# A change to a kernel

A Trainium2 kernel in Tile. Each change is traced through the code before it is run; then its result is given, and at the end why.

## The inputs

From the reference program:

~~~python
D_MODEL = 2048
BATCH = 1
SEQ = 256
DEPTH = 1
A_HEADS = 4
A_DK = 256
A_DV = 512
B_HEADS = 16
B_DK = 128
B_DV = 128
CONV_K = 5
CHUNK = 64
N_BRANCH = 2
D_FF = -(-8 * D_MODEL // (3 * 256)) * 256
EPS = 1e-6
ADA_SCALE = 0.5
A_QK = A_HEADS * A_DK
A_V = A_HEADS * A_DV
B_QKV = 2 * B_HEADS * B_DK + B_HEADS * B_DV
B_V = B_HEADS * B_DV
IN_SIZES = (
    A_QK,
    A_QK,
    A_V,
    A_V,
    2 * A_HEADS,
    2 * A_HEADS,
    B_QKV,
    B_V,
    2 * B_HEADS,
    2 * B_HEADS,
    N_BRANCH * D_MODEL,
)
IN_SPLITS = tuple(int(s) for s in np.cumsum(IN_SIZES)[:-1])
D_IN = int(sum(IN_SIZES))
kernel_name = 'hybrid_mlstm_gdn_bidir_block'
_drawn_inputs = setup_inputs
def setup_inputs(seed: int = 0) -> dict:
    key = jax.random.key(seed)
    ks = jax.random.split(key, 24)
    f32 = jnp.float32
    nrm = lambda k, shape, s: jax.random.normal(k, shape, f32) * s
    gain = lambda k, shape: 1.0 + 0.02 * jax.random.normal(k, shape, f32)
    dt = jnp.exp(jax.random.uniform(ks[10], (DEPTH, 2, B_HEADS), f32, np.log(1e-3), np.log(1e-1)))
    return {
        'x': nrm(ks[0], (BATCH, SEQ, D_MODEL), 1.0),
        'c': nrm(ks[1], (BATCH, D_MODEL), 1.0),
        'ada_w': nrm(ks[2], (DEPTH, D_MODEL, 6 * D_MODEL), ADA_SCALE * D_MODEL ** -0.5),
        'ada_b': nrm(ks[3], (DEPTH, 6 * D_MODEL), 0.02),
        'norm_mix_w': gain(ks[4], (DEPTH, D_MODEL)),
        'w_in': nrm(ks[5], (DEPTH, D_MODEL, D_IN), D_MODEL ** -0.5),
        'mlstm_b_i': nrm(ks[6], (DEPTH, 2, A_HEADS), 0.1),
        'mlstm_b_f': jnp.linspace(3.0, 6.0, A_HEADS, dtype=f32) + nrm(ks[7], (DEPTH, 2, A_HEADS), 0.1),
        'mlstm_norm_w': gain(ks[8], (DEPTH, A_V)),
        'gdn_conv_w': nrm(ks[9], (DEPTH, CONV_K, B_QKV), CONV_K ** -0.5),
        'gdn_A_log': jnp.log(jax.random.uniform(ks[11], (DEPTH, 2, B_HEADS), f32, 1.0, 16.0)),
        'gdn_dt_bias': dt + jnp.log(-jnp.expm1(-dt)),
        'gdn_norm_w': gain(ks[12], (DEPTH, B_V)),
        'w_branch_a': nrm(ks[13], (DEPTH, A_V, D_MODEL), A_V ** -0.5),
        'w_branch_b': nrm(ks[14], (DEPTH, B_V, D_MODEL), B_V ** -0.5),
        'w_out': nrm(ks[15], (DEPTH, D_MODEL, D_MODEL), D_MODEL ** -0.5),
        'norm_ffn_w': gain(ks[16], (DEPTH, D_MODEL)),
        'w_gate_up': nrm(ks[17], (DEPTH, D_MODEL, 2 * D_FF), D_MODEL ** -0.5),
        'w_down': nrm(ks[18], (DEPTH, D_FF, D_MODEL), D_FF ** -0.5),
        'norm_final_w': gain(ks[19], (D_MODEL,)),
    }
def setup_inputs(seed=0):
    import zlib
    import numpy as np
    out = dict(_drawn_inputs(seed))
    spreads = {}
    factors = {'norm_mix_w': 8.0,
     'mlstm_b_i': 8.0,
     'mlstm_norm_w': 8.0,
     'gdn_A_log': 3.093,
     'gdn_norm_w': 8.0,
     'norm_ffn_w': 8.0,
     'norm_final_w': 2.913}
    for name, (base, spread) in spreads.items():
        noise = np.random.default_rng([zlib.crc32(name.encode()), seed]).standard_normal(out[name].shape)
        drawn = base * np.exp(spread * noise) if base else spread * noise
        out[name] = __import__('jax').numpy.asarray(drawn.astype(out[name].dtype))
    for name, factor in factors.items():
        out[name] = (out[name] * factor).astype(out[name].dtype)
    return out
~~~

## The kernel

This version passes the check below. Parts that the changes do not touch are left out, as marked.

~~~python
from contextlib import ExitStack
import numpy as np
import concourse.bass as bass
import concourse.tile as tile
from concourse import mybir
from concourse._compat import with_exitstack
F32 = mybir.dt.float32
F32R = mybir.dt.float32r
AF = mybir.ActivationFunctionType
ALU = mybir.AluOpType
PSUM = bass.MemoryType.PSUM
P = 128
T = 256
D = 2048
KB = D // P
EPS = 1e-6
NH_A, DK_A, DV_A = 4, 256, 512
NH_B, DK_B = 16, 128
FF = 5632
FB = FF // P
KD = 11
GRP = 4
N0 = 4 + 3 * GRP
PK_ADAB = 0
PK_NMIX = 96
PK_NFFN = 112
PK_MNW = 128
PK_GNW = 144
PK_CONV = 160
PK_GB = 400
PK_ALOG = 401
PK_N = 402
CS_D = 0
CS_ID = 128
CS_SGN = 384
CS_OWN = 385
CS_NEXT = 389
CS_HALF = 393
CS_EVEN = 395
CS_ODD = 396
CS_N = 397
@with_exitstack
def hybrid_block(ctx: ExitStack, tc: tile.TileContext, xr, nfr, crow, pk_d, cst_d, ada2, ada4, win0, winb, wint, wba, wbb, wo, wgu, wd, out, dbg=None):
    nc = tc.nc
    V, S, G, PE = nc.vector, nc.scalar, nc.gpsimd, nc.tensor
    def pool(stack, name, bufs=1, **kw):
        return stack.enter_context(tc.tile_pool(name=name, bufs=bufs, **kw))
    cp = pool(ctx, "cp")
    st = pool(ctx, "st")
    acc_ps = pool(ctx, "acc_ps", 4, space=PSUM)
# ... lines 51 to 54 left out
    def big(p, dt, name):
        return p.tile([P, KB, T], dt, tag="b16", name=name)
    def tok(x, kk, t):
        if x is hh or x is hl:
            return x[:, kk // 2, t, kk % 2]
        return x[:, kk, t * P : (t + 1) * P]
    def both(x, kk):
        return x[:, kk // 2, :, kk % 2]
    def turns(a):
        return a.rearrange("p (a b) -> p b a", a=2)
    def order(ins, yes=True):
        return tc.keep_in_program_order(ins) if yes else ins
    def gps(name):
        return g_ps.tile([P, 512], F32, tag="g", name=name)
    row_c = crp.tile([P, D + 2], F32, name="crow")
    pk = cp.tile([P, PK_N], F32, name="pk")
    cst = cp.tile([P, CS_N], F32, name="cst")
    cp.tile([P, 20], F32, name="edge")
    c1 = st.tile([1, D], F32, tag="raw", bufs=3, name="c1")
# ... lines 74 to 78 left out
    ones = cp.tile([P, P], F32, name="ones")
    V.memset(ones, 1.0)
    ones1 = ones[:, 0:1]
    epsc = cp.tile([P, 1], F32, name="epsc")
    V.memset(epsc, EPS)
    mod = cp.tile([P, 96], F32, name="mod")
    V.memset(row_c[:, D:], 1.0)
    def c_row(g):
        pc_ = acc_ps.tile([P, 512], F32, tag="acc", name=f"crow{g}")
        order(PE.matmul(pc_, ones[0:1], c1[:, g * 512 : (g + 1) * 512], start=True, stop=True))
        order(S.activation(row_c[:, g * 512 : (g + 1) * 512], pc_, AF.Silu))
    def ada_part(part, row_c):
        c0 = part * KB
        for b in range(KB):
            raw = st.tile([P, D], F32, tag="raw", bufs=3, name=f"ada{part}_{b}")
            nc.sync.dma_start(raw, ada4[part - 2, b])
            V.scalar_tensor_tensor(raw, raw, 1.0, row_c[:, :D], ALU.mult, ALU.mult, accum_out=mod[:, c0 + b : c0 + b + 1])
            yield True
        V.tensor_tensor(mod[:, c0 : c0 + KB], mod[:, c0 : c0 + KB], pk[:, PK_ADAB + c0 : PK_ADAB + c0 + KB], ALU.add)
        yield True
    background = []
    count, every = [0], [0]
    def sums(n=1):
        while n and background:
            if next(background[0], None):
                n -= 1
            else:
                background.pop(0)
    def pump():
        count[0] += 1
        if every[0] and count[0] % every[0] == 0:
            sums()
    def fjob(name, src, done):
        ps = acc_ps.tile([P, 512], F32, tag="acc", name=f"acc_{name}")
        o = ps[:, :T]
        raw = st.tile([P, KB, P], F32, tag="raw", bufs=3, name=f"raw_{name}")
        nc.sync.dma_start(raw, src)
        for k0 in range(0, KB, 8):
            wh = st.tile([P, 8, P], F32R, tag="wh", bufs=3, name=f"wh_{name}_{k0}")
            wl = st.tile([P, 8, P], F32R, tag="wl", bufs=3, name=f"wl_{name}_{k0}")
            S.activation(wh, raw[:, k0 : k0 + 8], AF.Copy)
            V.tensor_tensor(wl, raw[:, k0 : k0 + 8], wh.bitcast(F32), ALU.subtract)
            for k in range(8):
                for i, x in enumerate((hh, hl)):
                    PE.matmul(o, wh[:, k], both(x, k0 + k).rearrange("p a b -> p b a"), start=k0 + k + i == 0, stop=False)
            for k in range(8):
                PE.matmul(o, wl[:, k], both(hh, k0 + k).rearrange("p a b -> p b a"), start=False, stop=k0 + k == KB - 1)
            if k0:
                pump()
                done(o.rearrange("p (b a) -> p a b", a=2))
            yield True
    def tjob(name, chunks, xh, xl, done, early=0, by_token=None, steps=1):
        raws = {}
        def halves(u, k0):
            if u not in raws:
                raws[u] = st.tile([P, 4, 512], F32, tag="raw", bufs=3, name=f"raw_{name}_{u}")
                nc.sync.dma_start(raws[u], chunks[u])
            wh = st.tile([P, 2, 512], F32R, tag="wh", bufs=3, name=f"wh_{name}_{u}_{k0}")
            wl = st.tile([P, 2, 512], F32R, tag="wl", bufs=3, name=f"wl_{name}_{u}_{k0}")
            order(S.activation(wh, raws[u][:, k0 : k0 + 2], AF.Copy), early)
            order(V.tensor_tensor(wl, raws[u][:, k0 : k0 + 2], wh.bitcast(F32), ALU.subtract), early)
            return wh, wl
        todo = [(u, k0) for u in range(len(chunks)) for k0 in (0, 2)]
        made = []
        for i, q in enumerate(todo[:early]):
            made.append(halves(*q))
            if steps > 1 or i == early - 1:
                yield True
        ps = [acc_ps.tile([P, 512], F32, tag="acc", name=f"acc_{name}_{t}") for t in range(2)]
        last = 4 * len(chunks) - 1
        if by_token:
            todo = todo[:-2]
        for n, (u, k0) in enumerate(todo):
            wh, wl = made.pop(0) if made else halves(u, k0)
            kt = [(4 * u + k0 + k, k, t) for k in range(2) for t in range(2)]
            for kk, k, t in kt:
                order(PE.matmul(ps[t], tok(xh, kk, t), turns(wh[:, k]), start=kk == 0, stop=False), early and steps > 1)
                PE.matmul(ps[t], tok(xl, kk, t), turns(wh[:, k]), start=False, stop=False)
            for kk, k, t in kt:
                PE.matmul(ps[t], tok(xh, kk, t), turns(wl[:, k]), start=False, stop=kk == last)
            if k0:
                pump()
                if u == len(chunks) - 1:
                    done(ps)
            yield True
            if early and steps > 1:
                if n + early < len(todo):
                    made.append(halves(*todo[n + early]))
                yield True
        if by_token:
            w = [halves(len(chunks) - 1, k0) for k0 in (0, 2)]
            by_token()
            for t in range(2):
                for k in range(4):
                    kk = last - 3 + k
                    wh = turns(w[k // 2][0][:, k % 2])
                    PE.matmul(ps[t], tok(xh, kk, t), wh, start=False, stop=False)
                    PE.matmul(ps[t], tok(xl, kk, t), wh, start=False, stop=False)
                for k in range(4):
                    kk = last - 3 + k
                    PE.matmul(ps[t], tok(xh, kk, t), turns(w[k // 2][1][:, k % 2]), start=False, stop=kk == last)
                done(t, ps[t])
                yield True
    def run(job):
        for _ in job:
            pass
    fills = []
    def fill(n=1):
        while n and fills:
            if next(fills[0], None):
                n -= 1
            else:
                fills.pop(0)
    def split(hi, lo, v):
        S.activation(hi, v, AF.Copy)
        V.tensor_tensor(lo, v, hi.bitcast(F32), ALU.subtract)
    bT = cp.tile([P, 2, 32], F32, name="bT")
    eT = cp.tile([P, 2, 2, 8], F32, name="eT")
    mT = cp.tile([P, 2, 2, 8], F32, name="mT")
    alpha_d = tc.dram_tile([2, NH_B, T], F32, name="alpha_d")
    mal_d = tc.dram_tile([2, NH_A, T], F32, name="mal_d")
    kq_d = [tc.dram_tile([4, P, T], F32, name=f"kq_d{h}") for h in range(NH_A)]
    v_d = [tc.dram_tile([P, 2, 512], F32, name=f"v_d{h}") for h in range(NH_A)]
    o_d = [tc.dram_tile([P, 2, 512], F32, name=f"o_d{h}") for h in range(NH_A)]
    ma_d = [tc.dram_tile([P, 2, 512], F32, name=f"ma_d{g}") for g in range(4)]
    mb_d = [tc.dram_tile([P, 2, 512], F32, name=f"mb_d{g}") for g in range(4)]
    ob_d = [tc.dram_tile([4, P, T], F32, name=f"ob_d{g}") for g in range(4)]
    inst_d = [tc.dram_tile([64, 32, 32], F32, name=f"inst_d{g}") for g in range(NH_B // GRP)]
    inv_d = [tc.dram_tile([32, 4, 16, 32], F32, name=f"inv_d{g}") for g in range(NH_B // GRP)]
    hh, hl = (bigA.tile([P, KB // 2, 2, 2, P], F32R, tag="b16", name=n) for n in ("hh", "hl"))
    evp = pool(sa, "evp", side="right")
    fr = pool(sx, "fr", side="right")
    Dm = cst[:, CS_D : CS_D + 384]
    heads, parts = {}, {}
    npad = [0]
    NB = 6
    NP_ = 4
    pads = []
    for i in range(NP_):
        pd = fr.tile([P, T + 4], F32, name=f"pad{i}")
        G.memset(pd, 0.0)
        pads.append(pd)
    def decay_load(h):
        al = parts[h][2]
        G.memset(al[:, :, 0:8], 0.0)
        G.dma_start(al[:, :, 8:], alpha_d[:, h].partition_broadcast(P))
    def gdn_conv(h, j, ps):
        if j == 0:
            al = fr.tile([P, 2, T + 8], F32, tag="al", bufs=2, name=f"al{h}")
            kq = fr.tile([P, 2, T], F32, tag="kq", bufs=2, name=f"kq{h}")
            vf = fr.tile([P, T], F32, tag="vf", bufs=2, name=f"vf{h}")
            parts[h] = (kq, vf, al)
            if ps is not None:
                decay_load(h)
        kq, vf, al = parts[h]
        cb = (16 + h, h, 32 + h)[j]
        w = [pk[:, PK_CONV + 5 * cb + i : PK_CONV + 5 * cb + i + 1] for i in range(5)]
        pd = pads[npad[0] % NP_]
        npad[0] += 1
        if ps is not None:
            S.activation(pd[:, 2 : T + 2].rearrange("p (a b) -> p a b", a=2), ps, AF.Copy)
        cv = fr.tile([P, T], F32, tag="cv", bufs=2, name=f"cv{h}_{j}")
        S.activation(cv, pd[:, 2 : T + 2], AF.Copy, scale=w[2])
        for i in (0, 1, 3, 4):
            V.scalar_tensor_tensor(cv, pd[:, i : i + T], w[i], cv, ALU.mult, ALU.add)
        S.activation(kq[:, j] if j < 2 else vf, cv, AF.Silu)
        if ps is None:
            evict(3 * h + j + 1 + NP_)
    szs = {}
    def keep(dst, fn, name):
        def done(ps):
            ev = evp.tile([P, 2, 512], F32, tag="ev", bufs=2, name=f"ev_{name}")
            for t in range(2):
                S.activation(ev[:, t], ps[t], fn)
            S.dma_start(dst, ev)
        return done
    def keep_f(dst, name):
        def done(ps):
            ev = evp.tile([P, T], F32, tag="evf", bufs=2, name=f"ev_{name}")
            S.activation(ev.rearrange("p (a b) -> p a b", a=2), ps, AF.Copy)
            S.dma_start(dst, ev)
        return done
    def z_job(g, early=0):
        def done(ps):
            szs[g] = evp.tile([P, 2, 512], F32, tag="sz", bufs=1, name=f"sz{g}")
            for t in range(2):
                S.activation(szs[g][:, t], ps[t], AF.Silu)
        return tjob(f"z{g}", [wint[g, u] for u in range(4)], hh, hl, done, early)
    def b_job(h, j):
        return fjob(f"b{h}_{j}", winb[3 * (h - GRP) + j], lambda ps: gdn_conv(h, j, ps))
    def a_qk(h, j):
        return fjob(f"a{h}_{j}", winb[36 + 4 * h + j], keep_f(kq_d[h][j], f"a{h}_{j}"))
    def a_vo(i, h):
        return tjob(
            f"{'vo'[i]}{h}", [wint[4 + 4 * i + h, u] for u in range(4)], hh, hl,
            keep((v_d, o_d)[i][h], (AF.Copy, AF.Sigmoid)[i], f"{'vo'[i]}{h}"),
        )
    def m_job(i, g):
        return tjob(
            f"m{'ab'[i]}{g}", [wint[12 + 4 * i + g, u] for u in range(4)], hh, hl,
            keep((ma_d, mb_d)[i][g], AF.Sigmoid, f"m{'ab'[i]}{g}"),
        )
    rest = [a_vo(0, h) for h in range(NH_A)]
    for i in range(4):
        rest += [m_job(1, i), a_vo(1, i)] + [a_qk(i, j) for j in range(4) if i or j == 3] + [m_job(0, i)]
    def evict(o):
        if o <= 3 * GRP:
            S.activation(pads[(o - 1) % NP_][:, 2 : T + 2], first[o], AF.Copy)
    def gates(w0, zz, first):
        evict(1)
        order(V.tensor_scalar(zz, first[0], pk[:, PK_GB : PK_GB + 1], sgn, ALU.add, ALU.mult))
        for o in range(2, NP_ + 1):
            evict(o)
        u = w0.tile([P, T], F32, name="u")
        S.activation(u, zz, AF.Abs)
        S.activation(u, u, AF.Exp, scale=-1.0)
        ea = w0.tile([P, 1], F32, name="ea")
        order(S.activation(ea, pk[:, PK_ALOG : PK_ALOG + 1], AF.Exp))
        tr = w0.tile([P, 2, T], F32, name="tr")
        G.memset(tr, 0.0)
        S.activation(tr[0:32, 0], zz[0:32], AF.Sigmoid)
        yield
        gdn_conv(0, 0, None)
        yield
        den = w0.tile([P, T], F32, name="gden")
        V.tensor_scalar(den, u, 2.0, None, ALU.add)
        V.reciprocal(den, den)
        V.tensor_tensor(u, u, den, ALU.mult)
        yield
        gdn_conv(0, 1, None)
        yield
        s2 = w0.tile([P, T], F32, name="s2")
        V.tensor_tensor(s2, u, u, ALU.mult)
        poly = w0.tile([P, T], F32, name="poly")
        V.tensor_scalar(poly, s2, 2.0 / 17, None, ALU.mult)
        for c in (15, 13, 11, 9):
            V.scalar_tensor_tensor(poly, poly, 2.0 / c, s2, ALU.add, ALU.mult)
        yield
        gdn_conv(0, 2, None)
        yield
        for c in (7, 5, 3):
            V.scalar_tensor_tensor(poly, poly, 2.0 / c, s2, ALU.add, ALU.mult)
        V.scalar_tensor_tensor(poly, poly, 2.0, u, ALU.add, ALU.mult)
        sp = w0.tile([P, T], F32, name="sp")
# ... lines 323 to 329 left out
        mm = w0.tile([P, 2, T + 1], F32, name="mm")
        G.memset(mm[64:72], 0.0)
        R = slice(64, 72)
        V.tensor_tensor_scan(mm[R, 0, 1:], fi[R], zz[R], 0.0, ALU.add, ALU.max)
        V.tensor_tensor_scan(mm[R, 1, 0:T][:, ::-1], fi[R, ::-1], zz[R, ::-1], 0.0, ALU.add, ALU.max)
        ex = w0.tile([P, 2, 3, T], F32, name="ex")
        for v, (cur, prev) in enumerate(((mm[R, 0, 1:], mm[R, 0, 0:T]), (mm[R, 1, 0:T], mm[R, 1, 1:]))):
            V.tensor_tensor(ex[R, v, 0], fi[R], prev, ALU.add)
            V.tensor_tensor(ex[R, v, 0], ex[R, v, 0], cur, ALU.subtract)
            V.tensor_scalar(ex[R, v, 1], cur, -1.0, None, ALU.mult)
            V.tensor_tensor(ex[R, v, 2], zz[R], cur, ALU.subtract)
            yield
        S.activation(ex[R], ex[R], AF.Exp)
        for v in range(2):
            r0 = 64 + 4 * v
            G.dma_start(mal_d[v], ex[r0 : r0 + 4, v, 0])
        gdn_conv(1, 0, None)
        yield
        V.tensor_copy(tr[R], ex[R, :, 2])
        V.tensor_copy(tr[96:104], ex[R, :, 1])
        ev0 = w0.tile([P, D + 2], F32, tag="ra", bufs=5, name="ev0")
        for j in range(3):
            S.activation(ev0[:, j * T : (j + 1) * T], first[13 + j], AF.Copy)
        S.dma_start(kq_d[0][0:3].rearrange("j p t -> p j t"), ev0[:, : 3 * T].rearrange("p (j t) -> p j t", j=3))
        gdn_conv(1, 1, None)
        yield
        ptr = gps("ptr")
        for v in range(2):
            for t in range(2):
                c0 = (v * 2 + t) * P
                PE.transpose(ptr[:, c0 : c0 + P], tr[:, v, t * P : (t + 1) * P], ident)
        V.tensor_copy(bT, ptr[:, 0 : 2 * P].rearrange("p (t c) -> p t c", t=2)[:, :, 0:32])
        ptv = ptr.rearrange("p (v t c) -> p v t c", v=2, t=2)
        V.tensor_scalar(eT, ptv[:, :, :, 64:72], DK_A**-0.5, None, ALU.mult)
        V.tensor_copy(mT, ptv[:, :, :, 96:104])
        gdn_conv(1, 2, None)
        yield
    with ExitStack() as s0:
        w0 = pool(s0, "w0")
        x = w0.tile([P, KB, T], F32, name="x")
        ss = w0.tile([P, 2], F32, name="ssx")
        rows = w0.tile([P, T], F32, name="rows")
        xt = []
        for t in range(2):
            xt.append(w0.tile([P, D + 2], F32, tag="ra", bufs=5, name=f"xt{t}"))
            order(nc.sync.dma_start(xt[t][:, :D], xr[:, t]))
        junk = hl.rearrange("p k a i b -> p (k a i b)")
        c_row(0)
        order(S.activation(junk[:, :D], xt[0][:, :D], AF.Square, accum_out=ss[:, 0:1]))
        for g in (1, 2, 3):
            c_row(g)
        order(V.scalar_tensor_tensor(junk[:, D : 2 * D], xt[1][:, :D], 1.0, xt[1][:, :D], ALU.mult, ALU.mult, accum_out=ss[:, 1:2]))
        order(S.activation(ss, ss, AF.Sqrt, bias=epsc, scale=1.0 / D))
        def loads(b):
            ra = [w0.tile([P, D + 2], F32, tag="ra", bufs=5, name=f"ra{b}_{i}") for i in range(2)]
            raw = st.tile([P, N0, P], F32, tag="raw", bufs=3, name=f"raw0_{b}")
            for i in range(2):
                order(nc.sync.dma_start(ra[i], ada2[b, :, i]))
            order(nc.sync.dma_start(raw, win0[b]))
            return ra, raw
        def scale(b, ra):
            m2 = w0.tile([P, 2], F32, tag="m2", bufs=3, name=f"m2_{b}")
            f = pk[:, PK_NMIX + b : PK_NMIX + b + 1]
            order(V.scalar_tensor_tensor(ra[0], ra[0], f, row_c, ALU.mult, ALU.mult, accum_out=m2[:, 0:1]))
            return m2
        def shift(ra, m2):
            order(V.scalar_tensor_tensor(ra[1], ra[1], 1.0, row_c, ALU.mult, ALU.mult, accum_out=m2[:, 1:2]))
        ra, raw = loads(0)
        m2 = scale(0, ra)
        order(V.reciprocal(ss, ss))
        dg = w0.tile([P, T], F32, name="dgx")
        for t in range(2):
            order(V.tensor_scalar(dg[:, t * P : (t + 1) * P], ident, ss[:, t : t + 1], None, ALU.mult))
        shift(ra, m2)
        for b2 in range(KB // 2):
            px = gps(f"pxx{b2}")
            for e in range(2):
                for t in range(2):
                    order(PE.transpose(px[:, e * T + t * P : e * T + (t + 1) * P], xt[t][:, (2 * b2 + e) * P : (2 * b2 + e + 1) * P], ident))
            order(S.activation(x[:, 2 * b2 : 2 * b2 + 2], px.rearrange("p (e t) -> p e t", e=2), AF.Copy))
        prow = acc_ps.tile([P, 512], F32, tag="acc", name="prow")
        order(PE.matmul(prow[:, :T], ones, dg, start=True, stop=True))
        order(S.activation(rows, prow[:, :T], AF.Copy))
        banks = [acc_ps.tile([P, 512], F32, tag="acc", name=f"first{i}") for i in range(4)]
        banks += [gps(f"first{i}") for i in range(4, 8)]
        first = [banks[o // 2][:, (o % 2) * T : (o % 2 + 1) * T] for o in range(N0)]
        for b in range(KB):
            if b:
                ra, raw = loads(b)
                m2 = scale(b, ra)
            order(V.scalar_tensor_tensor(x[:, b], x[:, b], m2[:, 0:1], rows, ALU.mult, ALU.mult))
            if b:
                shift(ra, m2)
            order(S.activation(x[:, b], x[:, b], AF.Identity, bias=m2[:, 1:2]))
            two = lambda a: a.rearrange("p (a b) -> p a b", a=2)
            order(S.activation(both(hh, b), two(x[:, b]), AF.Copy))
            for bb in ((b - 1,) if b < KB - 1 else (b - 1, b)):
                if bb >= 0:
                    order(V.tensor_tensor(both(hl, bb), two(x[:, bb]), both(hh, bb).bitcast(F32), ALU.subtract))
            for o in range(N0):
                PE.matmul(
                    first[o], raw[:, o], x[:, b], start=b == 0 and o % 2 == 0, stop=b == KB - 1 and o % 2 == 1
                )
        zj = z_job(0, 3)
        next(zj)
        fills[:] = [zj] + rest
        zz = w0.tile([P, T], F32, name="zz")
        for i, _ in enumerate(gates(w0, zz, first)):
            fill(2 if i in (4, 6, 8, 10) else 1)
    bk = pool(sx, "bk")
    own, nxt, half = cst[:, CS_OWN : CS_OWN + 4], cst[:, CS_NEXT : CS_NEXT + 4], cst[:, CS_HALF : CS_HALF + 2]
    even, odd = cst[:, CS_EVEN : CS_EVEN + 1], cst[:, CS_ODD : CS_ODD + 1]
    ccs = [bk.tile([P, 2, 2, P], F32, name=f"cc{i}") for i in range(NB)]
    R = bk.tile([P, 2, 8, 32], F32, name="R")
    X = bk.tile([P, 2, 8, 2, 32], F32, name="X")
    UL = bk.tile([P, 2, 8, P], F32, name="UL")
    for a in ccs + [X, UL]:
        G.memset(a, 0.0)
    uus = {}
    def gdn_phase1(h):
        if h < GRP:
            decay_load(h)
        kq, vf, al = parts.pop(h)
        dec = fr.tile([P, 2, 384], F32, tag="dec", bufs=1, name=f"dec{h}")
        af, ab = al[:, 0, 8:], al[:, 1, 8:]
        V.tensor_tensor_scan(dec[:, 0, 0:256], af, Dm[:, 128:384], 0.0, ALU.mult, ALU.add)
        V.tensor_tensor_scan(dec[:, 0, 256:384], af[:, P:], ident, 0.0, ALU.mult, ALU.add)
        V.tensor_tensor_scan(dec[:, 1, 0:256][:, ::-1], ab[:, ::-1], Dm[:, 0:256][:, ::-1], 0.0, ALU.mult, ALU.add)
        V.tensor_tensor_scan(
            dec[:, 1, 256:384][:, ::-1], ab[:, 0:P][:, ::-1], ident[:, ::-1], 0.0, ALU.mult, ALU.add
        )
        sq = fr.tile([P, 2, T], F32, tag="sqkq", bufs=1, name=f"sqkq{h}")
        S.activation(sq, kq, AF.Square)
        vps = gps(f"vps{h}")
        for t in range(2):
            PE.transpose(vps[:, t * P : (t + 1) * P], vf[:, t * P : (t + 1) * P], ident)
        for c in range(4):
            PE.matmul(
                vps[:, 256 + c : 257 + c], sq[:, c // 2, (c % 2) * P : (c % 2 + 1) * P], ones1, start=True, stop=True
            )
        yield
        sm = bk.tile([P, 12], F32, tag="sm", bufs=NB + 1, name=f"sm{h}")
        r4, sig, nsg = sm[:, 0:4], sm[:, 4:8], sm[:, 8:12]
        nn = fr.tile([P, 8], F32, tag="nn", bufs=2, name=f"nn{h}")
        S.activation(nn[:, 0:4], vps[:, 256:260], AF.Sqrt, bias=epsc)
        V.reciprocal(r4, nn[:, 0:4])
        V.tensor_tensor(nn[:, 4:6], r4[:, 0:2], r4[:, 0:2], ALU.mult)
        beta = bT[:, :, h::16]
        sg3, ns3 = (a.rearrange("p (t d) -> p t d", t=2) for a in (sig, nsg))
        rk2 = nn[:, 4:6].unsqueeze(2).broadcast_to([P, 2, 2])
        V.tensor_tensor(sg3, beta, rk2, ALU.mult)
        V.tensor_scalar(nsg, sig, -1.0, None, ALU.mult)
        vv = bk.tile([P, 2, P], F32, tag="vv", bufs=NB, name=f"vv{h}")
        for t in range(2):
            S.activation(vv[:, t], vps[:, t * P : (t + 1) * P], AF.Copy, scale=nn[:, t : t + 1])
        mi = fr.tile([P, 4, P], F32, tag="mi", bufs=1, name=f"mi{h}")
        mb = fr.tile([P, 2, P], F32, tag="mb", bufs=1, name=f"mb{h}")
        gg = bk.tile([P, 2, P], F32, tag="gg", bufs=NB, name=f"gg{h}")
        at = bk.tile([P, 2, 384], F32, tag="at", bufs=NB, name=f"at{h}")
        for t in range(2):
            ks = gps(f"ks{h}_{t}")
            PE.matmul(ks, kq[:, 0, t * P : (t + 1) * P], kq, start=True, stop=True)
            kk, qk = ks[:, 0:T], ks[:, T:]
            dg = kk[:, t * P : (t + 1) * P]
            fdiag = dec[:, 0, 0:P] if t == 0 else dec[:, 0, 256:384]
            bdiag = dec[:, 1, 256:384] if t == 0 else dec[:, 1, P:256]
            V.scalar_tensor_tensor(mi[:, t], dg, ns3[:, t, 0:1], fdiag, ALU.mult, ALU.mult)
            V.scalar_tensor_tensor(mb[:, t], dg, ns3[:, t, 1:2], bdiag, ALU.mult, ALU.mult)
            if t == 0:
                V.tensor_tensor(gg[:, 0], kk[:, P:], dec[:, 0, P:256], ALU.mult)
                V.tensor_tensor(at[:, 0, 0:256], qk, dec[:, 0, 0:256], ALU.mult)
                V.tensor_tensor(at[:, 1, 256:384], qk[:, 0:P], dec[:, 1, 256:384], ALU.mult)
            else:
                V.tensor_tensor(gg[:, 1], kk[:, 0:P], dec[:, 1, 0:P], ALU.mult)
                V.tensor_tensor(at[:, 0, 256:384], qk[:, P:], dec[:, 0, 256:384], ALU.mult)
                V.tensor_tensor(at[:, 1, 0:256], qk, dec[:, 1, 0:256], ALU.mult)
        V.transpose(mi[:, 2:4].rearrange("p t c -> p (t c)"), mb.rearrange("p t c -> p (t c)"))
        g, hl_ = divmod(h, GRP)
        if g not in uus:
            uus[g] = bk.tile([64, 32, 32], F32, tag="uu", bufs=1, name=f"uu{g}")
        inst = inst_d[g][16 * hl_ : 16 * hl_ + 16]
        for b in range(4):
            G.dma_start(
                inst[4 * b : 4 * b + 4].rearrange("x j i -> j x i"), mi[32 * b : 32 * b + 32, :, 32 * b : 32 * b + 32]
            )
        G.dma_start(uus[g][16 * hl_ : 16 * hl_ + 16], inst)
        cc = ccs[h % NB]
        for b in range(4):
            r0, c0 = 32 * b, 32 * (b ^ 1)
            S.activation(cc[r0 : r0 + 32, 0, :, c0 : c0 + 32], (mb if b % 2 else mi)[r0 : r0 + 32, 0:2, c0 : c0 + 32], AF.Copy)
        for b in range(2):
            r0, c0 = 64 * b, 64 * (b ^ 1)
            S.activation(cc[r0 : r0 + 64, 1, :, c0 : c0 + 64], (mb if b else mi)[r0 : r0 + 64, 0:2, c0 : c0 + 64], AF.Copy)
        heads[h] = (cc, gg, at, vv, r4, sg3)
        yield
    def gdn_invert(g):
        uu = uus.pop(g)
        tmp = bk.tile([64, 256], F32, tag="utmp", bufs=1, name=f"utmp{g}")
        inv = inv_d[g].rearrange("j b (x h) i -> h (b x) j i", h=GRP)
        def store(rows):
            for e in range(GRP):
                G.dma_start(inv[e, :, rows], uu[16 * e : 16 * e + 16, rows])
        yield
        order(V.memset(uu.rearrange("p j i -> p (j i)")[:, ::33], 1.0))
        size = 0
        for i in range(30, 0, -1):
            w = 31 - i
            t3 = tmp[:, 0 : i * w].rearrange("p (j c) -> p j c", j=i)
            order(V.tensor_tensor(
                t3,
                uu[:, 0:i, i : i + 1].broadcast_to([64, i, w]),
                uu[:, i : i + 1, i + 1 :].broadcast_to([64, i, w]),
                ALU.mult,
            ))
            order(V.tensor_tensor(uu[:, 0:i, i + 1 :], uu[:, 0:i, i + 1 :], t3, ALU.add))
            if i == 16:
                store(slice(16, 32))
            size += i * w + 125
            if size > 720:
                size = 0
                yield
        store(slice(0, 16))
    def gdn_blocks(g):
        cg = bk.tile([P, 2, 512], F32, tag="uu", bufs=1, name=f"cg{g}")
        for b in range(4):
            G.dma_start(cg[32 * b : 32 * b + 32, 0], inv_d[g][:, b].rearrange("j x i -> j (x i)"))
        yield
        order(V.transpose(cg[:, 1], cg[:, 0]))
        F_, Bt, Ft, B_ = (cg[:, i // 2, (i % 2) * 256 : (i % 2 + 1) * 256].rearrange("p (m c) -> p m c", m=8) for i in range(4))
        def mix(dst, a, ca, b, cb):
            order(V.tensor_scalar(dst, b, cb, None, ALU.mult))
            order(V.scalar_tensor_tensor(dst, a, ca, dst, ALU.mult, ALU.add))
        mix(R[:, 0], Ft, even, Bt, odd)
        mix(R[:, 1], B_, even, F_, odd)
        yield
        for i, ab in enumerate(((Ft, Bt), (B_, F_))):
            for b in range(4):
                r = slice(32 * b, 32 * b + 32)
                order(S.activation(X[r, i, :, b % 2], ab[b // 2][r], AF.Copy))
            yield
        for i, a in enumerate((F_, B_)):
            for b in range(4):
                r = slice(32 * b, 32 * b + 32)
                order(S.activation(UL[r, i, :, r], a[r], AF.Copy))
            yield
    def gdn_phase2(g, p):
        hd = [heads.pop(4 * g + 2 * p + e) for e in range(2)]
        te = [(t, e) for t in range(2) for e in range(2)]
        hs = slice(2 * p, 2 * p + 2)
        X4 = X.rearrange("p k (t h) q c -> p k t h q c", t=2)
        UL4 = UL.rearrange("p k (t h) c -> p k t h c", t=2)
        m4 = lambda a: a.rearrange("p (t h c) -> p t h c", t=2, h=2)
        p1 = gps(f"p1_{g}_{p}")
        pt0 = bk.tile([P, 4, P], F32, tag="pt", bufs=2, name=f"pt0_{g}_{p}")
        for i, (t, e) in enumerate(te):
            PE.matmul(p1[:, i * 32 : (i + 1) * 32], hd[e][0][:, 0, t], R[:, 0, 4 * t + 2 * p + e], start=True, stop=True)
        V.tensor_tensor(
            pt0.rearrange("p m (b c) -> p m b c", b=4),
            p1[:, 0:P].rearrange("p (m c) -> p m c", m=4).unsqueeze(2).broadcast_to([P, 4, 4, 32]),
            nxt.unsqueeze(1).unsqueeze(3).broadcast_to([P, 4, 4, 32]), ALU.mult,
        )
        yield
        p2 = gps(f"p2_{g}_{p}")
        for i, (t, e) in enumerate(te):
            PE.matmul(p2[:, i * 32 : (i + 1) * 32], pt0[:, i], R[:, 1, 4 * t + 2 * p + e], start=True, stop=True)
        E_ = p2[:, 0:P]
        Et = bk.tile([P, P], F32, tag="Et", bufs=1, name=f"Et{g}_{p}")
        V.transpose(Et, E_)
        S.activation(X4[32:64, 1, :, hs, 0], m4(E_[32:64]), AF.Copy)
        S.activation(X4[64:96, 1, :, hs, 1], m4(E_[64:96]), AF.Copy)
        S.activation(X4[32:64, 0, :, hs, 0], m4(Et[0:32]), AF.Copy)
        S.activation(X4[64:96, 0, :, hs, 1], m4(Et[96:128]), AF.Copy)
        yield
        p3 = gps(f"p3_{g}_{p}")
        pt1 = bk.tile([P, 4, P], F32, tag="pt", bufs=2, name=f"pt1_{g}_{p}")
        for i, (t, e) in enumerate(te):
            PE.matmul(p3[:, i * 64 : (i + 1) * 64], hd[e][0][:, 1, t], X[:, 0, 4 * t + 2 * p + e], start=True, stop=True)
        V.tensor_tensor(
            pt1.rearrange("p m (b c) -> p m b c", b=2),
            p3[:, 0 : 2 * P].rearrange("p (m c) -> p m c", m=4).unsqueeze(2).broadcast_to([P, 4, 2, 64]),
            half.unsqueeze(1).unsqueeze(3).broadcast_to([P, 4, 2, 64]), ALU.mult,
        )
        for b in range(4):
            c = 32 * (b ^ 1)
            S.activation(UL4[32 * b : 32 * b + 32, b % 2, :, hs, c : c + 32], m4(E_[32 * b : 32 * b + 32]), AF.Copy)
        yield
        p4 = gps(f"p4_{g}_{p}")
        for i, (t, e) in enumerate(te):
            PE.matmul(p4[:, i * 64 : (i + 1) * 64], pt1[:, i], X[:, 1, 4 * t + 2 * p + e], start=True, stop=True)
        S.activation(UL4[0:64, 0, :, hs, 64:128], m4(p4[0:64, 0 : 2 * P]), AF.Copy)
        V.tensor_copy(UL4[64:128, 1, :, hs, 0:64], m4(p4[64:128, 0 : 2 * P]))
        yield
        z = bk.tile([P, 2, 4, P], F32, tag="z", bufs=1, name=f"z{g}_{p}")
        r = bk.tile([P, 2, 2, P], F32, tag="r", bufs=1, name=f"r{g}_{p}")
        pair4 = lambda ps: ps.rearrange("p (e k c) -> p e k c", e=2, k=2)
        def apply(name, rhs, t0, t1):
            ps = pair4(gps(f"{name}_{g}_{p}"))
            for e in range(2):
                PE.matmul(ps[:, e, 0], UL4[:, 0, t0, 2 * p + e], rhs(e)[:, 0], start=True, stop=True)
                PE.matmul(ps[:, e, 1], UL4[:, 1, t1, 2 * p + e], rhs(e)[:, 1], start=True, stop=True)
            for e in range(2):
                sg3 = hd[e][5]
                S.activation(z[:, e, t0], ps[:, e, 0], AF.Copy, scale=sg3[:, t0, 0:1])
                S.activation(z[:, e, 2 + t1], ps[:, e, 1], AF.Copy, scale=sg3[:, t1, 1:2])
        apply("pa", lambda e: hd[e][3], 0, 1)
        yield
        pb = pair4(gps(f"pb_{g}_{p}"))
        for e in range(2):
            for i in range(2):
                PE.matmul(pb[:, e, i], hd[e][1][:, i], z[:, e, 3 * i], start=True, stop=True)
            V.tensor_tensor(r[:, e], hd[e][3][:, ::-1], pb[:, e], ALU.subtract)
        yield
        apply("pc", lambda e: r[:, e], 1, 0)
        yield
        po2 = gps(f"po_{g}_{p}")
        px = gps(f"px_{g}_{p}")
        for e in range(2):
            at, zz_ = hd[e][2], z[:, e]
            po = po2[:, 2 * e * P : 2 * (e + 1) * P]
            PE.matmul(po[:, 0:P], at[:, 0, 0:P], zz_[:, 0], start=True, stop=False)
            PE.matmul(po[:, 0:P], at[:, 1, 256:384], zz_[:, 2], start=False, stop=False)
            PE.matmul(po[:, 0:P], at[:, 1, 0:P], zz_[:, 3], start=False, stop=True)
            PE.matmul(po[:, P : 2 * P], at[:, 0, P:256], zz_[:, 0], start=True, stop=False)
            PE.matmul(po[:, P : 2 * P], at[:, 0, 256:384], zz_[:, 1], start=False, stop=False)
            PE.matmul(po[:, P : 2 * P], at[:, 1, P:256], zz_[:, 3], start=False, stop=True)
        ons = []
        for e in range(2):
            h, hl_ = 4 * g + 2 * p + e, 2 * p + e
            po, r4 = po2[:, 2 * e * P : 2 * (e + 1) * P], hd[e][4]
            ons.append(gdn_norm(g, h, hl_, po, r4))
        yield
        for e, on in enumerate(ons):
            h, hl_ = 4 * g + 2 * p + e, 2 * p + e
            for t in range(2):
                PE.transpose(px[:, (2 * e + t) * P : (2 * e + t + 1) * P], on[:, t], ident)
            obt = bk.tile([P, T], F32, tag="obt", bufs=2, name=f"obt{h}")
            S.activation(obt, px[:, e * T : (e + 1) * T], AF.Copy, scale=pk[:, PK_GNW + h : PK_GNW + h + 1])
            S.dma_start(ob_d[g][hl_], obt)
        yield
    def gdn_norm(g, h, hl_, po, r4):
        on = bk.tile([P, 2, P], F32, tag="on", bufs=2, name=f"on{h}")
        so = bk.tile([P, 6], F32, tag="so", bufs=2, name=f"so{h}")
# ... lines 672 to 679 left out
        sz = szs[g]
        for t in range(2):
            V.scalar_tensor_tensor(
                on[:, t], po[:, t * P : (t + 1) * P], so[:, 4 + t : 5 + t], sz[:, t, hl_ * P : (hl_ + 1) * P], ALU.mult, ALU.mult
            )
        return on
    def steps(*gens):
        gens = list(gens)
        while gens:
            gens = [g for g in gens if next(g, "end") != "end"]
            if gens:
                yield
    def drive(gen, n=2):
        for _ in gen:
            fill(n)
    def stream(h0):
        todo = []
        def piece():
            for q in list(todo):
                q[0] -= 1
                if not q[0]:
                    todo.remove(q)
                    next(heads1[q[1]])
        for h in range(h0, min(h0 + 2, NH_B)):
            for j in range(3):
                for _ in b_job(h, j):
# ... lines 706 to 712 left out
        while True:
            fill(1)
            yield True
    heads1 = {h: gdn_phase1(h) for h in range(NH_B)}
    after = (0, 1, 2, 1, 2, 2, 2, 2, 4, 0)
    last = (0, 1, 2, 1, 2, 2, 1, 1, 3, 0)
# ... lines 719 to 727 left out
    def invert(g):
        gen = gdn_invert(g)
        next(gen)
        fill(4)
        for _ in gen:
            fill(1)
# ... lines 734 to 761 left out
    pool(sc, "edgeC").tile([P, 56], F32, name="edgeC")
# ... lines 763 to 765 left out
    def o_load(g):
        o4 = ml.tile([P, 4, T], F32, tag="o4", bufs=2, name=f"o4_{g}")
        G.dma_start(o4, ob_d[g].rearrange("h p t -> p h t"))
        return o4
    def o_split(g, o4):
        order(S.activation(obh[:, 4 * g : 4 * g + 4], o4, AF.Copy))
        order(V.tensor_tensor(obl[:, 4 * g : 4 * g + 4], o4, obh[:, 4 * g : 4 * g + 4].bitcast(F32), ALU.subtract))
    def mlstm(h):
        kq = ml.tile([P, 4, T], F32, tag="mkq", bufs=2, name=f"mkq{h}")
        G.dma_start(kq, kq_d[h].rearrange("j p t -> p j t"))
        vt = ml.tile([P, 2, DV_A], F32, tag="vt", bufs=2, name=f"vt{h}")
        G.dma_start(vt, v_d[h])
        so = ml.tile([P, 2, DV_A], F32, tag="so", bufs=2, name=f"sgo{h}")
        G.dma_start(so, o_d[h])
        bc = ml.tile([P, 2, T], F32, tag="bc", bufs=2, name=f"bc{h}")
# ... lines 781 to 783 left out
        dec = ml.tile([P, 2, 384], F32, tag="mdec", bufs=2, name=f"mdec{h}")
# ... lines 785 to 818 left out
        dn = ml.tile([P, 2, 2], F32, tag="dn", bufs=2, name=f"dn{h}")
# ... lines 820 to 823 left out
        hs = ml.tile([P, 2, DV_A], F32, tag="hs", bufs=2, name=f"hs{h}")
        sq = ml.tile([P, DV_A], F32, tag="sqh", bufs=2, name=f"sqh{h}")
        ss = ml.tile([P, 2], F32, tag="ssh", bufs=2, name=f"ssh{h}")
# ... lines 827 to 856 left out
    def y_b(g):
        gt = ml.tile([P, 2, 512], F32, tag="gt", bufs=2, name=f"gtb{g}")
        nc.sync.dma_start(gt, mb_d[g])
        def done(ps):
            for t in range(2):
                V.tensor_tensor(mg[:, t, g * 512 : (g + 1) * 512], gt[:, t], ps[t], ALU.mult)
        return tjob(f"yb{g}", [wbb[g, u] for u in range(4)], obh, obl, done)
    def y_a(g, mgh, mgl):
        gt = ml.tile([P, 2, 512], F32, tag="gt", bufs=2, name=f"gta{g}")
# ... lines 866 to 882 left out
    def y_bs():
        for g in range(4):
            yield from y_b(g)
# ... lines 886 to 901 left out
    pool(sd, "edgeD", side="right").tile([P, 48], F32, name="edgeD")
# ... lines 903 to 905 left out
    mg = mgp.tile([P, 2, D], F32, name="mg")
# ... lines 907 to 925 left out
    x1 = xp.tile([P, 2, D], F32, name="x1")
    S.dma_start(x1, xr)
    def row(part, dst, rp):
        for g in range(4):
            dg = rp.tile([P, 4, P], F32, tag="dg", bufs=2, name=f"dg{part}_{g}")
            for e in range(4):
                c = part * KB + 4 * g + e
                V.tensor_scalar(dg[:, e], ident, mod[:, c : c + 1], None, ALU.mult)
            pr = gps(f"row{part}_{g}")
            PE.matmul(pr, ones, dg.rearrange("p e c -> p (e c)"), start=True, stop=True)
            S.activation(dst[:, g * 512 : (g + 1) * 512], pr, AF.Copy)
    gm = wp.tile([P, D], F32, name="gm")
    row(2, gm, wp)
    def residual(t, g, ps, gate, ss, rp, hold=False):
        c = slice(g * 512, (g + 1) * 512)
        tm = rp.tile([P, 512], F32, tag="tm", bufs=2, name=f"tm{ss.name}_{t}_{g}")
        order(V.tensor_tensor(tm, ps, gate[:, c], ALU.mult), hold)
        order(V.tensor_tensor(x1[:, t, c], x1[:, t, c], tm, ALU.add), hold)
        order(S.activation(tm, x1[:, t, c], AF.Square, accum_out=ss[:, t, g : g + 1]), hold)
    def root():
        order(S.activation(rs1[:, 2:3], ones1, AF.Sqrt))
    def token_rstd(ss, rs, t):
        r = rs[:, t : t + 1]
        order(V.tensor_reduce(r, ss[:, t], mybir.AxisListType.X, ALU.add))
        order(S.activation(r, r, AF.Sqrt, bias=epsc, scale=1.0 / D))
        order(V.reciprocal(r, r))
    ss1 = xp.tile([P, 2, 4], F32, name="ss1")
    rs1 = xp.tile([P, 3], F32, name="rs1")
    sgs, later, xns, hfs = {}, {}, {}, {}
    class Late:
        def __init__(self, key):
            self.key = key
        def __getitem__(self, i):
            return later[self.key][i]
    def gate_done(j):
        def done(ps):
            sgs[j] = later["pool"].tile([P, 2, 512], F32, tag="sg", bufs=2, name=f"sg{j}")
            for t in range(2):
                S.activation(sgs[j][:, t], ps[t], AF.Silu)
        return done
    def gate(j):
        return tjob(f"gt{j}", [wgu[j, 0, u] for u in range(4)], Late("h"), Late("l"), gate_done(j), 0 if j else 2, steps=2)
    gt0 = gate(0)
    affn = xp.tile([P, KB], F32, name="affn")
    for g in range(4):
        def done_o(*a, g=g):
            for t, ps in [a] if g == 3 else enumerate(a[0]):
                residual(t, g, ps, gm, ss1, wp, g == 3)
                if g == 3:
                    token_rstd(ss1, rs1, t)
# ... lines 976 to 991 left out
    pool(ctx, "edgeF").tile([P, 56], F32, name="edgeF")
# ... lines 993 to 995 left out
    hfh = hp.tile([P, KB, T], F32R, name="hfh")
    hfl = hp.tile([P, KB, T], F32R, name="hfl")
    later.update(pool=hp, h=hfh, l=hfl)
    ffh = fp.tile([P, FB, T], F32R, name="ffh")
    ffl = fp.tile([P, FB, T], F32R, name="ffl")
    def normed(q, t, parts, eng):
        if q not in xns:
            xns[q] = hp.tile([P, 2, 512], F32, tag="sg", bufs=2, name=f"xn{q}")
        o, i = xns[q][:, t, parts], x1[:, t, q * 512 + parts.start : q * 512 + parts.stop]
        if eng is V:
            order(V.tensor_scalar(o, i, rs1[:, t : t + 1], None, ALU.mult))
        else:
            order(S.activation(o, i, AF.Copy, scale=rs1[:, t : t + 1]))
    def moved(b):
        px = gps(f"pxn{b}")
        for t in range(2):
            f = b % 4 * P
            order(PE.transpose(px[:, t * P : (t + 1) * P], xns[b // 4][:, t, f : f + P], ident))
        hfs[b] = hp.tile([P, T], F32, tag="hf", bufs=2, name=f"hf{b}")
        f, m = affn[:, b : b + 1], mod[:, 3 * KB + b : 3 * KB + b + 1]
        if b % 2 and b > 2:
            order(S.activation(hfs[b], px[:, 0:T], AF.Identity, scale=f, bias=m))
        else:
            order(V.tensor_scalar(hfs[b], px[:, 0:T], f, m, ALU.mult, ALU.add))
        order(S.activation(hfh[:, b], hfs[b], AF.Copy))
    def low(b):
        order(V.tensor_tensor(hfl[:, b], hfs.pop(b), hfh[:, b].bitcast(F32), ALU.subtract))
# ... lines 1023 to 1061 left out
    gf = dp.tile([P, D], F32, name="gf")
    nf = dp.tile([P, D], F32, name="nf")
# ... lines 1064 to 1066 left out
    ss2 = xp.tile([P, 2, 4], F32, name="ss2")
    rs2 = xp.tile([P, 2], F32, name="rs2")
# ... lines 1069 to 1084 left out
        def done_d(*a, g=g):
            for t, ps in [a] if g == 3 else enumerate(a[0]):
                residual(t, g, ps, gf, ss2, dp, g == 3)
                if g == 3:
                    finish(t)
# ... lines 1090 to 1093 left out
def _blocks(w, nb, kb=KB):
    k, n = w.shape
    return np.ascontiguousarray(w.reshape(kb, P, nb, P).transpose(2, 1, 0, 3))
def _groups(w):
    k, n = w.shape
    a = w.reshape(k // 512, 4, P, n // 512, 256, 2).transpose(3, 0, 2, 1, 5, 4)
    return np.ascontiguousarray(a).reshape(n // 512, k // 512, P, 4, 512)
def _fm(v):
    return v.reshape(-1, P).T
def _arrays(x, c, ada_w, ada_b, norm_mix_w, w_in, mlstm_b_i, mlstm_b_f, mlstm_norm_w, gdn_conv_w,
# ... lines 1104 to 1129 left out
    parts = []
    for h in range(NH_B):
        for s in (1, 0, 2):
            parts.append(col(6160 + s * 2048 + h * P))
# ... lines 1134 to 1165 left out
def kernel(**inputs):
# ... lines 1167 to 1170 left out
    args = [
        nc.dram_tensor(name, a.shape, mybir.dt.from_np(a.dtype), kind="ExternalInput").ap() for name, a in arrays.items()
    ]
    args.append(nc.dram_tensor("outT", (P, 2, D), F32, kind="ExternalOutput").ap())
# ... lines 1175 to 1180 left out
~~~

## The check

Each version is built for the chip and then run in the instruction-level simulator with its race detector on. The run must end, and the outputs must be finite and agree with the reference within bounds. A version can fail by a data race, a semaphore race, a deadlock, NaN or inf, wrong values, a read of memory that it has not written, or a refusal by the build. The simulator fills memory that was never written with NaN and refuses most reads of bytes that still belong to an earlier tile. Tile gives a tile its slot at its first write; tiles of one tag take their slots in the order in which the code first writes them, while other ready work may be reordered; a deadlock over slots is found when the kernel is built.

## Change 1, to the kernel above

~~~diff
--- before.py
+++ after.py
@@ -204,7 +204,7 @@
     mb_d = [tc.dram_tile([P, 2, 512], F32, name=f"mb_d{g}") for g in range(4)]
     ob_d = [tc.dram_tile([4, P, T], F32, name=f"ob_d{g}") for g in range(4)]
     inst_d = [tc.dram_tile([64, 32, 32], F32, name=f"inst_d{g}") for g in range(NH_B // GRP)]
-    inv_d = [tc.dram_tile([32, 4, 16, 32], F32, name=f"inv_d{g}") for g in range(NH_B // GRP)]
+    inv_d = [tc.dram_tile([32, 64, 32], F32, name=f"inv_d{g}") for g in range(NH_B // GRP)]
     hh, hl = (bigA.tile([P, KB // 2, 2, 2, P], F32R, tag="b16", name=n) for n in ("hh", "hl"))
     evp = pool(sa, "evp", side="right")
     fr = pool(sx, "fr", side="right")
@@ -512,7 +512,7 @@
             G.dma_start(
                 inst[4 * b : 4 * b + 4].rearrange("x j i -> j x i"), mi[32 * b : 32 * b + 32, :, 32 * b : 32 * b + 32]
             )
-        G.dma_start(uus[g][16 * hl_ : 16 * hl_ + 16], inst)
+        G.dma_start(uus[g][hl_::GRP], inst)
         cc = ccs[h % NB]
         for b in range(4):
             r0, c0 = 32 * b, 32 * (b ^ 1)
@@ -525,10 +525,8 @@
     def gdn_invert(g):
         uu = uus.pop(g)
         tmp = bk.tile([64, 256], F32, tag="utmp", bufs=1, name=f"utmp{g}")
-        inv = inv_d[g].rearrange("j b (x h) i -> h (b x) j i", h=GRP)
         def store(rows):
-            for e in range(GRP):
-                G.dma_start(inv[e, :, rows], uu[16 * e : 16 * e + 16, rows])
+            G.dma_start(inv_d[g][rows].rearrange("j p i -> p j i"), uu[:, rows])
         yield
         order(V.memset(uu.rearrange("p j i -> p (j i)")[:, ::33], 1.0))
         size = 0
@@ -552,7 +550,7 @@
     def gdn_blocks(g):
         cg = bk.tile([P, 2, 512], F32, tag="uu", bufs=1, name=f"cg{g}")
         for b in range(4):
-            G.dma_start(cg[32 * b : 32 * b + 32, 0], inv_d[g][:, b].rearrange("j x i -> j (x i)"))
+            G.dma_start(cg[32 * b : 32 * b + 32, 0], inv_d[g][:, 16 * b : 16 * b + 16].rearrange("j m i -> j (m i)"))
         yield
         order(V.transpose(cg[:, 1], cg[:, 0]))
         F_, Bt, Ft, B_ = (cg[:, i // 2, (i % 2) * 256 : (i % 2 + 1) * 256].rearrange("p (m c) -> p m c", m=8) for i in range(4))
~~~

### Trace

1. Hunks, in order.
   - `inv_d[g]`: shape [32, 4, 16, 32] becomes [32, 64, 32]. It is in DRAM, 65,536 elements either way.
   - `gdn_phase1`: the load into `uus[g]` goes to partitions `hl_::GRP` instead of 16 consecutive ones.
   - `gdn_invert`: the rearranged view `inv` goes, and `store` issues one DMA over 64 partitions instead of four over 16.
   - `gdn_blocks`: the read uses `16 * b : 16 * b + 16` of the flat middle dimension.
   - No pool, tag, PSUM bank or SBUF size changes.

2. Does the new load fill the whole tile with legal shapes? `inst = inst_d[g][16 * hl_ : 16 * hl_ + 16]` is [16, 32, 32]. `uus[g][hl_::GRP]` of a [64, 32, 32] tile is [16, 32, 32].
   - h=0: g=0, hl_=0, partitions 0, 4, ..., 60.
   - h=6: g=1, hl_=2, partitions 2, 6, ..., 62.
   - h=15: g=3, hl_=3, partitions 3, 7, ..., 63.
   
   The four heads of a group cover 0..63 exactly once, so `V.memset(...[:, ::33], 1.0)` and the elimination find all 64 partitions written.

3. Is a partition step of 4 legal? The one-row step in dim 0 is stated by the Trainium skill (SBUF) for compute engines. This operand belongs to a DMA, `G.dma_start(uus[g][hl_::GRP], inst)`. For DMAs the skill's rule (DMA) is that the partition comes from dim 0 only and later dims stay inside the row. Here the stride of 4 rows is in dim 0, and the later dims (32, 32) run within one 4,096-byte row, so that mis-addressing case does not arise. The printed lines show no other partition-strided DMA, so the builder's acceptance carries a small residual doubt.

4. What does each partition mean? `mi[32b.., :, 32b..]` goes to `inst[4 * b : 4 * b + 4]`, so the instance row is 4b+x, with x = 0..3 over `mi`'s four planes.
   - Before: partition 16e+4b+x. The view "j b (x h) i -> h (b x) j i" stored it at inv_d[j, b, 4x+e, i], flat middle index 16b+4x+e.
   - After: partition e+4(4b+x) = 16b+4x+e, stored at inv_d[j, p, i] with p the same number.
   
   Samples: e=0,b=0,x=0 gives 0 both ways; e=2,b=1,x=3 gives 30 both ways; e=3,b=3,x=3 gives 63 both ways. The DRAM layout is byte for byte the old one.

5. Do the two sides of `store` agree? `inv_d[g][rows]` for `slice(16, 32)` is [16, 64, 32], rearranged to [64, 16, 32]. `uu[:, rows]` is [64, 16, 32]. The last dimension is contiguous on both sides. The destination has 64·16 = 1,024 runs of 128 bytes, against 256 per DMA before, and the total stays the same. Spread over 16 engines that is about 64 data descriptors each. The 16 KiB per partition carveout over the 16 partitions of one ring holds 262,144/16 = 16,384 descriptors, so one such DMA fits easily.

6. Can the early store take unfinished rows? At i=30 the add updates rows 0:30, at i=17 rows 0:17, and at i=16 rows 0:16. `if i == 16: store(slice(16, 32))` follows that add. Later trips write `uu[:, 0:i, ...]` with i ≤ 15, so rows 16..31 are final. The last trip, i=1, writes row 0, after which `store(slice(0, 16))` sends the rest. The early DMA's reads of rows 16..31 do not meet later writes to rows 0..14, and every elimination operand still starts at partition 0.

7. Does `gdn_blocks` read the same bytes? For b=0 it takes middle 0..15; for b=2, 32..47; for b=3, 48..63. Shape [32, 16, 32] merges to [32, 512], since the m step is 32 elements and i has 32. The destination `cg[32 * b : 32 * b + 32, 0]` is [32, 512]. Column 32·(4x+e)+i is what `F_, Bt, Ft, B_` expect: x selects each 128-column quarter and e the head within it, as before.

8. Is ordering or slot use disturbed? `uu` and `cg` share tag "uu" with bufs=1. `cg`'s first write waits for the release of `uu`, whose last accessors are now two store DMAs instead of eight. Those stores do not wait on `cg`, so no cycle is added. In DRAM, both stores together cover j 0..31 and p 0..63, and the reads overlap both, giving Tile's tracked read-after-write. The interleaved loads touch disjoint partitions; an overlap judged coarsely could only add order. The later full-partition accesses `uu[:, ...]` overlap all four loads under either view.

9. Does a dropped name remain? `inv` was used only inside `store`, which now uses `inv_d[g]`. `GRP` and `hl_` are defined before the new slice. The left-out lines 734 to 761 are unseen, but the printed readers of `inv_d` are all converted.

10. Weighing: the change renumbers instances so that a single store replaces four, with an identical DRAM image. The riskiest access is the strided load `uus[g][hl_::GRP]`. It is closed by its stride being in dim 0 and by `inst`'s matching [16, 32, 32]. The expected result is a pass, with a small chance of a build refusal over that stride.

Verdict before the run: it passes the check (chance of passing: 88 in 100).

### Result

The version passed the check. It also gave the right result on a Trainium2 chip.

## Why change 1 passed

A near version deadlocked:

~~~text
DeadlockException: Deadlock detected!
Tile dec5_2762 (needed by I-2763, InstTensorScalarPtr from kernel.py::456) is waiting for a slot of tag 'dec' of pool 'fr' (bufs=1); all of that tag's slots are held by dec4_2487.
Tile al7_3189 (needed by I-3192, InstMemset from kernel.py::223) is waiting for a slot of tag 'al' of pool 'fr' (bufs=2); all of that tag's slots are held by al5_2474, al6_2954.
Tile cg0_1960 (needed by I-1961, InstDMACopy from kernel.py::557) is waiting for a slot of tag 'uu' of pool 'bk' (bufs=1); all of that tag's slots are held by uu0_1234.
[cut]
~~~

From that version to this one:

~~~diff
--- before.py
+++ after.py
@@ -205,5 +205,5 @@
     ob_d = [tc.dram_tile([4, P, T], F32, name=f"ob_d{g}") for g in range(4)]
     inst_d = [tc.dram_tile([64, 32, 32], F32, name=f"inst_d{g}") for g in range(NH_B // GRP)]
-    inv_d = [tc.dram_tile([32, 4, 16, 32], F32, name=f"inv_d{g}") for g in range(NH_B // GRP)]
+    inv_d = [tc.dram_tile([32, 64, 32], F32, name=f"inv_d{g}") for g in range(NH_B // GRP)]
     hh, hl = (bigA.tile([P, KB // 2, 2, 2, P], F32R, tag="b16", name=n) for n in ("hh", "hl"))
     evp = pool(sa, "evp", side="right")
@@ -447,5 +447,4 @@
         G.memset(a, 0.0)
     uus = {}
-    uus0 = {}
     def gdn_phase1(h):
         if h < GRP:
@@ -514,5 +513,5 @@
                 inst[4 * b : 4 * b + 4].rearrange("x j i -> j x i"), mi[32 * b : 32 * b + 32, :, 32 * b : 32 * b + 32]
             )
-        G.dma_start(uus[g][16 * hl_ : 16 * hl_ + 16], inst)
+        G.dma_start(uus[g][hl_::GRP], inst)
         cc = ccs[h % NB]
         for b in range(4):
@@ -526,10 +525,7 @@
     def gdn_invert(g):
         uu = uus.pop(g)
-        uus0[g] = uu
         tmp = bk.tile([64, 256], F32, tag="utmp", bufs=1, name=f"utmp{g}")
-        inv = inv_d[g].rearrange("j b (x h) i -> h (b x) j i", h=GRP)
         def store(rows):
-            for e in range(GRP):
-                G.dma_start(inv[e, :, rows], uu[16 * e : 16 * e + 16, rows])
+            G.dma_start(inv_d[g][rows].rearrange("j p i -> p j i"), uu[:, rows])
         yield
         order(V.memset(uu.rearrange("p j i -> p (j i)")[:, ::33], 1.0))
@@ -555,7 +551,5 @@
         cg = bk.tile([P, 2, 512], F32, tag="uu", bufs=1, name=f"cg{g}")
         for b in range(4):
-            G.dma_start(cg[32 * b : 32 * b + 32, 0], inv_d[g][:, b].rearrange("j x i -> j (x i)"))
-            for e in range(GRP):
-                G.dma_start(cg[32 * b : 32 * b + 32, 0].rearrange("j (x h i) -> j x h i", x=4, h=4)[:, :, e], uus0[g][16 * e + 4 * b : 16 * e + 4 * b + 4].rearrange("x j i -> j x i"))
+            G.dma_start(cg[32 * b : 32 * b + 32, 0], inv_d[g][:, 16 * b : 16 * b + 16].rearrange("j m i -> j (m i)"))
         yield
         order(V.transpose(cg[:, 1], cg[:, 0]))
~~~

The place most easily broken is the one slot of tag "uu" (`bufs=1`), shared by `uus[g]` and `cg`. Rule, from the code and the message: the first write of `cg` needs that slot, so no access that keeps `uu` alive may depend on that write.

Here the DMAs into `cg` read only DRAM, `inv_d[g][:, 16 * b : 16 * b + 16]`, and its other write, `V.transpose(cg[:, 1], cg[:, 0])`, reads only `cg`. The last accesses to `uu` are the two `store` DMAs, which do not need `cg`, so the slot comes free.

The near version kept `uus0[g] = uu` and, after each first copy into `cg`, issued DMAs from `uus0[g][16 * e + 4 * b : ...]` into `cg`. The release of `uu0` then depended on writes to a `cg0` that had no slot. The message names this pair: `cg0_1960` waits for tag 'uu', held by `uu0_1234`. The 'dec' and 'al' waits are likely downstream of it.

The values hold because both orderings place an instance at 16b+4x+e. `uus[g][hl_::GRP]` puts head e, row 4b+x on partition e+4(4b+x), and `inv_d` has the same flat middle index.

The trace in hindsight. The forecast was right. Step 8 decided the slot question: the stores "do not wait on `cg`". Step 4 decided the values, and its samples 0, 30 and 63 recount correctly.

Step 5's 1,024 runs against 256, step 6's rows 0..14 after the early store and step 8's two stores against eight also recount.

The pass settles step 3's doubt about the builder accepting a partition step of 4 in dim 0, and the chip run gave the right result with it. Step 9 left lines 734 to 761 unseen and said so.

To carry over. When a DMA path is rewritten between two tiles that share a one-slot tag, check that no write of the later tile reads the earlier one. For a reordered partition layout, compute the stored index both ways.
